# A change to a kernel

A Trainium2 kernel in Tile for eight cores. Each change is traced through the code before it is run; then its result is given, and at the end why.

## The inputs

From the reference program:

~~~python
D_MODEL = 1024
BATCH = 1
SEQ = 512
DEPTH = 1
D_MIX = D_MODEL
D_SSM = D_MIX // 2
D_FNO = D_MIX - D_SSM
SSM_GROUP = 16
N_SSM_GROUPS = D_SSM // SSM_GROUP
SSM_STATE = 64
N_FOURIER_GROUPS = 4
FOURIER_GROUP = D_FNO // N_FOURIER_GROUPS
DT_MIN = 1e-3
DT_MAX = 1e-1
PEER_HEADS = 8
PEER_NKEYS = 128
PEER_EXPERTS = PEER_NKEYS * PEER_NKEYS
PEER_TOPK = 16
PEER_QDIM = 256
PEER_HALF = PEER_QDIM // 2
PEER_BLOCK = 128
RMS_EPS = 1e-6
kernel_name = "hybrid_s5_fnet_peer_encoder_block"
~~~

The reference program's inputs, by name, type and shape, before any split over the cores:

~~~text
x: bfloat16 [1, 512, 1024]
norm1_g: bfloat16 [1, 1024]
w_in: bfloat16 [1, 1024, 1024]
ssm_a_re: bfloat16 [1, 2, 32, 64]
ssm_a_im: bfloat16 [1, 2, 32, 64]
ssm_log_step: bfloat16 [1, 2, 32]
ssm_b_re: bfloat16 [1, 2, 32, 64, 16]
ssm_b_im: bfloat16 [1, 2, 32, 64, 16]
ssm_c_re: bfloat16 [1, 2, 32, 16, 64]
ssm_c_im: bfloat16 [1, 2, 32, 16, 64]
ssm_d: bfloat16 [1, 32, 16]
w_glu: bfloat16 [1, 512, 512]
w_fourier: bfloat16 [1, 4, 128, 128]
w_out: bfloat16 [1, 1024, 1024]
norm2_g: bfloat16 [1, 1024]
w_query: bfloat16 [1, 1024, 2048]
sub_keys: bfloat16 [1, 8, 2, 128, 128]
expert_u: bfloat16 [1, 16384, 1024]
expert_v: bfloat16 [1, 16384, 1024]
final_g: bfloat16 [1024]
~~~

## The kernel

This version passes the check below. Parts that the changes do not touch are left out, as marked.

~~~python
import math
import ml_dtypes
import numpy as np
import concourse.bass as bass
from concourse import mybir
A = mybir.AluOpType
AF = mybir.ActivationFunctionType
BF = mybir.dt.bfloat16
F32 = mybir.dt.float32
U32 = mybir.dt.uint32
ET = mybir.EngineType
U16 = mybir.dt.uint16
# ... lines 13 to 19 left out
def input_shard_spec():
    return {
# ... lines 22 to 30 left out
        "w_query": (None, None, ALL8),
        "sub_keys": (None, ALL8, None, None, None),
# ... lines 33 to 35 left out
def _consts():
    bf = ml_dtypes.bfloat16
    n = np.arange(128)
    cc = np.cos(2 * np.pi * np.outer(n, n) / 128) / 16
    sc = np.sin(2 * np.pi * np.outer(n, n) / 128) / 16
    ew = np.zeros((128, 240))
    ew[np.arange(16), 112 + np.arange(16)] = 1.0
    e4 = (n[None, :] % 4 == n[:, None]).astype(np.float32)
    cbf = np.concatenate([np.eye(128), cc, sc, ew, e4], axis=1).astype(bf)
    tab = np.zeros((128, 4, 2, 512))
    s = np.arange(512)
    for lo in range(2):
        for tau in range(4):
            t = np.arange(64) * 8 + 2 * tau + lo
            ang = 2 * np.pi * (np.outer(t, s) % 512) / 512
            tab[lo * 64:(lo + 1) * 64, tau, 0] = np.cos(ang) / 16
            tab[lo * 64:(lo + 1) * 64, tau, 1] = -np.sin(ang) / 16
    tab = tab.astype(bf)
    kidx = np.zeros((4, 82))
    torder = np.array([0, 2, 4, 6, 1, 3, 5, 7])
    for d in range(2):
        for q in range(2):
            k = np.arange(9) if d == 0 else 8 - np.arange(9)
            w = 7 - torder if d == 0 else torder
            kidx[d * 2 + q] = np.concatenate([k, w, [1], 8 * np.arange(64)])
# ... lines 61 to 75 stand in the diff
    def bc(ap, dim, shape):
        return ap.unsqueeze(dim).to_broadcast(shape)
    def pe_t(o, i, idn):
        T.transpose(o, i, idn)
    with (
        nc.allow_non_contiguous_dma(reason="small parameter loads"),
        nc.allow_low_precision(reason="bf16 operands"),
        tc.sbuf_pool(name="sb", bufs=1) as sp,
        tc.tile_pool(name="ps", bufs=2, space=PSUM) as pp,
        tc.tile_pool(name="dr", bufs=1, space=bass.MemoryType.DRAM) as dp,
        tc.manual_schedule(engines={ET.PE, ET.Activation, ET.DVE, ET.Pool}),
    ):
        def ps_tp():
            return pp.tile([128, 1024], BF, name="tp", tag="tp")
        def ps_mm():
            return pp.tile([128, 512], F32, name="mm", tag="mm")
        def ps_acc(dt=F32):
            return pp.tile([128, 512 if dt == F32 else 1024], dt, name="acc", tag="acc", bufs=4)
        def warm(n):
            w_ = ps_acc()
            for _ in range(n):
                T.matmul(w_[:, 0:512], lhsT=ident, rhs=cbf[:, 0:512], start=True, stop=True)
        class Region:
            def __init__(self, off, size):
                self.off, self.end = off, off + size
                self.cur = off
            def tile(self, name, shape, dt=F32):
                n = SIZE[dt]
                for d in shape[1:]:
                    n *= d
                n = (n + 31) // 32 * 32
                assert self.cur + n <= self.end, (name, self.cur + n - self.end)
                t_ = sp.tile(shape, dt, name=name, offset=self.cur)
                self.cur += n
                return t_
            def sub(self, size):
                r = Region(self.cur, size)
                self.cur += size
                assert self.cur <= self.end
                return r
            def again(self):
                return Region(self.off, self.end - self.off)
# ... lines 118 to 124 stand in the diff
        h2T = mem.tile("h2T", [128, 8, 64], BF)
# ... lines 126 to 132 stand in the diff
            mem.sub(16 * K), mem.sub(8 * K), mem.sub(8 * K), mem.sub(8 * K))
        rM = mem
        x2d = dp.tile([64, 1024], F32, name="x2d")
        bm = rH.tile("bm", [128, 4, 2, 2, 128], BF)
        cm = rH.tile("cm", [128, 4, 2, 2, 128], BF)
        xT = rV.tile("xT", [128, 4, 8, 128], BF)
        win_s = rV.tile("win_s", [128, 8, 64], BF)
        win_f = rV.tile("win_f", [128, 8, 128], BF)
        winT = rV.tile("winT", [128, 1024], BF)
        W = rV.tile("W", [128, 8, 192], BF)
        rWt = rV.sub(4 * 2304)
        wtmp = [rWt.tile(f"w{i}", [128, 4, 9, 16]) for i in range(4)]
        wc = rV.tile("wc", [128, 4, 2, 8, 16], BF)
        rVa = rV.sub(4 * K + 640)
        rVc = rQ.again()
        U = [rU.tile(f"U{i}", [128, 4, 1024], BF) for i in range(4)]
        wq = rS.tile("wq", [128, 8, 256], BF)
        sk = rS.tile("sk", [128, 2, 128], BF)
        skT = rS.tile("skT", [128, 2, 128], BF)
        wout = rW.tile("wout", [128, 8, 1024], BF)
        wglu = rG.tile("wglu", [64, 8, 512], BF)
        tab = rT.tile("tab", [128, 4, 2, 512], BF)
        x_sb = rX.tile("x_sb", [128, 4, 1024], BF)
        xown = rM.tile("xown", [128, 512], BF)
        rMr = rM.sub(3 * K + 512)
        rMt = rM.sub(2 * K)
        lsr = rM.tile("lsr", [128, 4], BF)
        are = rM.tile("are", [128, 4], BF)
# ... lines 161 to 168 stand in the diff
        for g in range(2):
            src = ins["ssm_log_step"][0].rearrange("d (q g) -> g d q", g=2)[g]
            (nc.scalar, nc.sync)[g].dma_start(
                out=lsr[g * 64:(g + 1) * 64, :].rearrange("p (d q) -> p d q", d=2),
                in_=bc(src, 0, [64, 2, 2]),
            )
        for eng, t_, nm in ((nc.sync, aim, "ssm_a_im"), (nc.gpsimd, are, "ssm_a_re")):
            eng.dma_start(
                out=t_[:].rearrange("p (d q) -> p d q", d=2),
# ... lines 178 to 191 stand in the diff
                nc.sync.dma_start(out=x_sb[lo * 64:(lo + 1) * 64, 2 * th_:2 * th_ + 2, :],
# ... lines 193 to 205 stand in the diff
        load_x(1)
        for g in range(2):
            nc.sync.dma_start(out=dv[g * 64:g * 64 + 16], in_=ins["ssm_d"][0].rearrange("g c -> c g"))
        for i in range(4):
            nc.sync.dma_start(out=tab[:, i], in_=tab_d[:, i])
        ue = ins["expert_u"][0].rearrange("(b i p) d -> b i p d", p=128, i=4)
        def after(dma, inst):
            tc.add_manual_dep(dma.ins, inst.ins.name,
                              mybir.DependencyInfo(mybir.DependencyClass.Sync, mybir.DependencyReason.DATA),
                              reason="keeps the DMA queues free for an exchange")
        def load_u(b, inst=None):
            for i in range(4):
                d_ = nc.sync.dma_start(out=U[b][:, i, :], in_=ue[b, i])
                if inst is not None:
                    after(d_, inst)
# ... lines 221 to 228 stand in the diff
        for dh in range(2):
            nc.sync.dma_start(
# ... lines 231 to 246 stand in the diff
        st = rM.tile("st", [128, 4, 2, 64], BF)
        V.memset(bm[:], 0.0)
        V.memset(cm[:], 0.0)
        V.memset(st[:], 0.0)
        step = rM.tile("step", [128, 4])
        ar = rM.tile("ar", [128, 4])
        at = rM.tile("at", [128, 4])
# ... lines 254 to 260 stand in the diff
        V.tensor_tensor(out=mag[:], in0=bc(ar[:], 2, [128, 4, 20]), in1=kix[:, :, 0:20], op=A.mult)
        V.scalar_tensor_tensor(out=at[:], in0=aim[:], scalar=1.0 / (2 * math.pi), in1=step[:],
                               op0=A.mult, op1=A.mult)
        S.activation(mag[:], mag[:], AF.Exp)
        S.activation(ztab[:, 1:2], ztab[:, 0:1], AF.Sin)
        def trig(reg, lo_, n):
            an = reg.tile(f"an{n}", [128, 2, 4, n])
            rnd = reg.tile(f"rnd{n}", [128, 2, 4, n])
            return (
                lambda e: e.tensor_tensor(out=an[:, 0], in0=bc(at[:], 2, [128, 4, n]),
                                          in1=kix[:, :, lo_:lo_ + n], op=A.mult),
                lambda e: e.tensor_scalar(out=an[:, 1], in0=an[:, 0], scalar1=0.25, scalar2=None, op0=A.add),
                lambda e: e.tensor_scalar(out=rnd[:], in0=an[:], scalar1=MAGIC, scalar2=MAGIC, op0=A.add,
                                          op1=A.subtract),
                lambda e: e.tensor_tensor(out=an[:], in0=an[:], in1=rnd[:], op=A.subtract),
                lambda dst: S.activation(dst[:], an[:], AF.Sin, scale=6.2831845),
            )
        trs = rM.tile("trs", [128, 2, 4, 18])
        trr = rMr.tile("trr", [128, 2, 4, 64])
        ts_ = trig(rVa.again(), 0, 18)
        tr_ = trig(rVc, 18, 64)
        for f in tr_[:2]:
            f(P)
        ts_[0](V)
        V.tensor_tensor(out=den[:, 0], in0=are[:], in1=are[:], op=A.mult)
        V.tensor_tensor(out=tm[:], in0=aim[:], in1=aim[:], op=A.mult)
        ts_[1](V)
        V.tensor_tensor(out=den[:, 0], in0=den[:, 0], in1=tm[:], op=A.add)
        ts_[2](V)
        V.reciprocal(den[:, 0], den[:, 0])
        ts_[3](V)
        ts_[4](trs)
        V.tensor_tensor(out=ari[:, 0], in0=are[:], in1=den[:, 0], op=A.mult)
        V.tensor_tensor(out=ari[:, 1], in0=aim[:], in1=den[:, 0], op=A.mult)
        ss = rM.tile("ss", [128, 4])
        rst = rM.tile("rst", [128, 4])
        junk = rMt.again().tile("junk", [128, 1024], BF)
        def xt(tau, tpx):
            for a in range(8):
                pe_t(tpx[:, a * 128:(a + 1) * 128], x_sb[:, tau, a * 128:(a + 1) * 128], ident)
            return lambda e: e(out=xT[:, tau].rearrange("p a t -> p (a t)"), in_=tpx[:])
        def sq(tau):
            S.activation(junk[:], x_sb[:, tau, :], AF.Square, accum_out=ss[:, tau:tau + 1])
        warm(4)
        xev0 = xt(0, ps_acc(BF))
        xev1 = xt(1, ps_acc(BF))
        sq(0)
# ... lines 308 to 324 stand in the diff
        pw = rM.tile("pw", [128, 2, 4, 18])
        npw = rM.tile("npw", [128, 2, 4, 9])
        V.tensor_tensor(out=pw[:, 1], in0=mag[:, :, 0:18], in1=trs[:, 0], op=A.mult)
        V.tensor_tensor(out=pw[:, 0], in0=mag[:, :, 0:18], in1=trs[:, 1], op=A.mult)
        t1 = rM.tile("t1", [128, 4, 4])
        cc_ = rM.tile("cc_", [128, 3, 4])
        V.tensor_tensor(out=t1[:, 1], in0=pw[:, 1, :, 17], in1=ari[:, 1], op=A.mult)
        V.tensor_tensor(out=t1[:, 3], in0=pw[:, 1, :, 17], in1=ari[:, 0], op=A.mult)
        V.scalar_tensor_tensor(out=t1[:, 0], in0=pw[:, 0, :, 17], scalar=-1.0, in1=ari[:, 0], op0=A.add, op1=A.mult)
        V.scalar_tensor_tensor(out=t1[:, 2], in0=pw[:, 0, :, 17], scalar=-1.0, in1=ari[:, 1], op0=A.add, op1=A.mult)
        V.tensor_tensor(out=cc_[:, 0], in0=t1[:, 0], in1=t1[:, 1], op=A.add)
        V.tensor_tensor(out=cc_[:, 2], in0=t1[:, 3], in1=t1[:, 2], op=A.subtract)
        V.tensor_tensor(out=cc_[:, 1], in0=t1[:, 2], in1=t1[:, 3], op=A.subtract)
        bb = rM.tile("bb", [128, 2, 4, 16])
        tb = rM.tile("tb", [128, 2, 4, 16])
        V.tensor_tensor(out=bb[:], in0=br[:], in1=cc_[:, 0].unsqueeze(1).unsqueeze(3).to_broadcast([128, 2, 4, 16]),
                        op=A.mult)
        V.tensor_tensor(out=tb[:], in0=br[:, ::-1], in1=bc(cc_[:, 1:3], 3, [128, 2, 4, 16]), op=A.mult)
        V.tensor_scalar(out=npw[:], in0=pw[:, :, :, 0:9], scalar1=-1.0, scalar2=None, op0=A.mult)
        V.tensor_tensor(out=bb[:], in0=bb[:], in1=tb[:], op=A.add)
        def outer(eng, o, scal, mat, n):
            eng.tensor_tensor(
                out=o, in0=bc(scal, 3, [128, 4, n, 16]), in1=bc(mat, 2, [128, 4, n, 16]), op=A.mult
            )
# ... lines 349 to 361 stand in the diff
        for ri in range(2):
            pe_t(tpc[:, ri * 128:(ri + 1) * 128], cl[:, ri].rearrange("p a b -> p (a b)"), ident)
        for h in range(2):
            V.tensor_tensor(out=W[:, 4 * h:4 * h + 4, 64:192], in0=w2ps[h][:].rearrange("p (a c) -> p a c", a=4),
                            in1=bc(g1[:, 4 * h:4 * h + 4], 2, [128, 4, 128]), op=A.mult)
        xev2(V.tensor_copy)
        rVb = rVa.again()
        csel = rVb.tile("csel", [128, 2, 4, 16])
        for g in range(2):
            V.tensor_copy(
                out=csel[g * 64:(g + 1) * 64],
                in_=tpc[g * 64:(g + 1) * 64, 0:256].rearrange(
                    "p (r a g c) -> p r a g c", r=2, g=2, c=16)[:, :, :, g, :],
            )
        V.tensor_tensor(out=wc[:, :, 1], in0=w3, in1=w4, op=A.add)
        xev3(V.tensor_copy)
        sq(2)
        sq(3)
        V.tensor_scalar(out=rst[:], in0=ss[:], scalar1=1.0 / 1024, scalar2=1e-6, op0=A.mult, op1=A.add)
# ... lines 381 to 383 left out
        outer(P, v3[:], npw[:, 1], csel[:, 0], 9)
        P.tensor_tensor(out=rst[:], in0=rst[:], in1=mhalf[:], op=A.pow)
        outer(P, v4[:], npw[:, 0], csel[:, 1], 9)
        P.tensor_tensor(out=clm[:, :, 1], in0=v3[:], in1=v4[:], op=A.add)
        tr_[3](V)
        zs = rM.tile("zs", [128, 2, 2, 4, 16], BF)
        zc = rM.tile("zc", [128, 4, 128], BF)
        zps = [ps_mm(), ps_mm()]
        def z(tau):
            zp = zps[tau // 2][:, (tau % 2) * 192:(tau % 2) * 192 + 192]
            for a in range(8):
                T.matmul(zp, lhsT=xT[:, tau, a, :], rhs=W[:, a, :], start=a == 0, stop=a == 7)
# ... lines 396 to 399 left out
        def zcev(tau):
            zp = zps[tau // 2][:, (tau % 2) * 192:(tau % 2) * 192 + 192]
            S.activation(zc[:, tau, :], zp[:, 64:192], AF.Copy, scale=rst[:, tau:tau + 1])
        def bmt(g):
            tpp = ps_tp()
            sl = slice(g * 64, (g + 1) * 64)
            for i in range(16):
                dq, ri, lo = i // 4, (i // 2) % 2, i % 2
                pe_t(tpp[sl, i * 64:(i + 1) * 64],
                     wc[sl, dq, ri, lo * 4:lo * 4 + 4, :].rearrange("p t c -> p (t c)"), ident[sl, sl])
            src = tpp[sl, :].rearrange("p (a k) -> p a k", k=64)
            dst = bm[sl, :, :, :, sl].rearrange("p a r l k -> p (a r l) k")
            if g:
                V.tensor_copy(out=dst, in_=src)
            else:
                S.copy(out=dst, in_=src)
        z(0)
        z(1)
        outer(V, v1[:], pw[:, 0, :, 0:9], csel[:, 0], 9)
        zev(0)
        zev(1)
        bmt(0)
        z(2)
        outer(V, v2[:], pw[:, 1, :, 0:9], csel[:, 1], 9)
        bmt(1)
        z(3)
        tr_[4](trr)
        zev(2)
        zev(3)
# ... lines 429 to 435 stand in the diff
        p1, p2, ws, rbc = [rXa.tile(nm, [128, 4, 2, 64]) for nm in ("p1", "p2", "ws", "rbc")]
# ... lines 437 to 443 stand in the diff
        P.tensor_copy(out=rbc[:].rearrange("p a r n -> p a (r n)"), in_=bc(mag[:, :, 19], 2, [128, 4, 128]))
# ... lines 445 to 455 stand in the diff
                for ri in range(2):
                    dq = 2 * d + q
                    o = xps[:, (dq * 2 + ri) * 64:(dq * 2 + ri) * 64 + 64]
                    for lo in range(2):
                        r = uT[:, q, lo, :] if d == 0 else uT[:, q, lo, ::-1]
                        T.matmul(o, lhsT=bm[:, dq, ri, lo, :], rhs=r, start=lo == 0, stop=lo == 1)
        fps = ps_mm()
        def four(tau):
            for cs in range(2):
                T.matmul(fps[64:128, :], lhsT=zc[:, tau, cs * 64:(cs + 1) * 64], rhs=tab[:, tau, cs, :],
                         start=tau == 0 and cs == 0, stop=tau == 3 and cs == 1)
        four(0)
        kps = [ps_acc(), ps_acc()]
        for g in range(4):
            q, g2_ = g % 2, g // 2
            if g == 2:
                four(1)
            sl = slice(g2_ * 64, (g2_ + 1) * 64)
            def lh(d, ri):
                return bbh[sl, ri, 2 * d + q, :]
            def rh(d, ri, k0, k1):
                return clm[sl, 2 * d + q, ri, k0:k1, :].rearrange("p k c -> p (k c)")
            o = kps[g2_][0:16, q * 256:q * 256 + 240]
            for ri in range(2):
                T.matmul(o[:, 128:240], lhsT=lh(0, ri), rhs=rh(0, ri, 1, 8), start=ri == 0, stop=ri == 1)
# ... lines 481 to 494 stand in the diff
                P.tensor_copy(
                    cm[g * 64:(g + 1) * 64, 2 * d:2 * d + 2, :, g, :],
                    clm[g * 64:(g + 1) * 64, 2 * d:2 * d + 2, :, k0:k0 + 8, :].rearrange(
                        "p q r k c -> p q r (k c)"))
        rWm = rWt.again()
        ysb = rWm.tile("ysb", [64, 8, 4, 16], BF)
        mix = rWm.tile("mix", [128, 8, 64], BF)
        mixT = rWm.tile("mixT", [128, 8, 64], BF)
        tt_ = rMt.again().tile("tt_", [128, 2, 2, 2, 128], BF)
        tps = [ps_acc(), ps_acc()]
        for g in range(2):
            for q in range(2):
                for lo in range(2):
                    col = (lo * 2 + g) * 128
                    for tau in range(4):
                        blk = g * 4 + tau
                        w0 = (7 - 2 * tau - lo) * 16
                        T.matmul(tps[q][:, col:col + 128],
                                 lhsT=cbf[0:16, 384 + 112 - blk * 16:384 + 240 - blk * 16],
                                 rhs=kb[:, 2 * g + q, w0:w0 + 128],
                                 start=tau == 0, stop=tau == 3)
        four(2)
        four(3)
        for q in range(2):
            S.copy(out=tt_[:, q].rearrange("p l g k -> p (l g k)"), in_=tps[q][:])
        xv4 = xps[:].rearrange("p (a r n) -> p a r n", a=4, r=2)
        cosb = bc(cosr, 2, [128, 4, 2, 64])
        V.tensor_tensor(out=p1[:], in0=xv4, in1=cosb, op=A.mult)
        V.tensor_tensor(out=p2[:, :, 0, :], in0=xv4[:, :, 1, :], in1=sinr, op=A.mult)
        V.scalar_tensor_tensor(out=p2[:, :, 1, :], in0=xv4[:, :, 0, :], scalar=-1.0, in1=sinr,
                               op0=A.mult, op1=A.mult)
        V.tensor_tensor(out=p1[:], in0=p1[:], in1=p2[:], op=A.add)
        V.tensor_tensor_scan(out=ws[:].rearrange("p a r n -> p (a r n)"),
                             data0=rbc[:].rearrange("p a r n -> p (a r n)"),
                             data1=p1[:].rearrange("p a r n -> p (a r n)"),
                             initial=0.0, op0=A.mult, op1=A.add)
        q1 = p1
        q2 = p2
# ... lines 533 to 539 stand in the diff
        V.tensor_tensor(out=st[:, 2:4, :, 62::-1].rearrange("p a r n -> p (a r) n"),
# ... lines 541 to 546 stand in the diff
            for d in range(2):
                for ri in range(2):
                    T.matmul(o, lhsT=st[:, 2 * d + q, ri, :],
                             rhs=cm[:, 2 * d + q, ri].rearrange("p g k -> p (g k)"),
                             start=d == 0 and ri == 0, stop=False)
        for q in range(2):
            o = yps[q][0:64, 0:256]
            for lo in range(2):
                T.matmul(o, lhsT=uT[:, q, lo, :], rhs=tt_[:, q, lo].rearrange("p g k -> p (g k)"),
# ... lines 556 to 562 stand in the diff
        mixv = mix[0:64].rearrange("p s (c t) -> p s c t", t=8)
        S.copy(out=mixv[:, :, :, 0:4], in_=tpy[0][0:64, 0:256].rearrange("p (t s c) -> p s c t", t=4, s=8))
        V.tensor_copy(out=mixv[:, :, :, 4:8],
                               in_=tpy[1][0:64, 0:256].rearrange("p (t s c) -> p s c t", t=4, s=8))
        with tc.collective(replica_groups=G8, shared_outs=[mixT[:]], sems=1) as cc:
# ... lines 568 to 578 stand in the diff
        sg = rMr2.tile("sg", [128, 4, 64], BF)
        y2 = rMr2.tile("y2", [128, 4, 64], BF)
        f2 = rMr2.tile("f2", [128, 4, 64], BF)
        for g in range(2):
            gs = slice(g * 64, g * 64 + 64)
            V.tensor_copy(out=y2[gs], in_=mixT[0:64, g::2, :])
            P.tensor_copy(out=f2[gs], in_=mixT[64:128, g::2, :])
        gps = ps_mm()
        for j in range(4):
            for r in range(8):
                T.matmul(gps[:, j * 64:(j + 1) * 64], lhsT=wglu[:, r, j * 128:(j + 1) * 128],
                         rhs=mixT[0:64, r, :], start=r == 0, stop=r == 7)
        S.activation(sg[:].rearrange("p j t -> p (j t)"), gps[:, 0:256], AF.Tanh, scale=0.5)
        V.tensor_scalar(out=sg[:], in0=sg[:], scalar1=0.5, scalar2=0.5, op0=A.mult, op1=A.add)
        V.tensor_tensor(out=y2[:], in0=sg[:], in1=y2[:], op=A.mult)
        ops = [ps_mm(), ps_acc()]
        def proj(src, c0, nh):
            for j in range(4):
                for dh in range(2):
                    n0 = dh * 512 + nh * 256
                    T.matmul(ops[nh][dh * 64:(dh + 1) * 64, 0:256], lhsT=src[:, j, :],
                             rhs=wout[:, c0 + j, n0:n0 + 256], start=c0 + j == 4, stop=c0 + j == 3)
        proj(f2, 4, 0)
        proj(f2, 4, 1)
        proj(y2, 0, 0)
        proj(y2, 0, 1)
        s2 = rM.tile("s2", [128, 2])
        jk2 = rMr2.tile("jk2", [128, 512], BF)
        for nh in range(2):
# ... lines 608 to 622 stand in the diff
        h2x = [rHa.tile(f"h2x{i}", [128, 8, 4, 64], BF) for i in range(2)]
        def h2a(a):
            return h2x[a % 4 // 2][:, :, a // 4 * 2 + a % 2, :]
        h2Tv = h2T[:].rearrange("p (i h j) t -> p i h j t", i=2, h=2)
        V.tensor_scalar(out=h2n[:], in0=x2[:], scalar1=r2[:], scalar2=None, op0=A.mult)
        tph = [ps_tp(), ps_tp()]
        for j in range(4):
            pe_t(tph[j // 2][:, j % 2 * 128:(j % 2 + 1) * 128], h2n[:, j * 128:(j + 1) * 128], ident)
        for i in range(2):
# ... lines 632 to 649 stand in the diff
        ve = ins["expert_v"][0].rearrange("(i p) d -> i p d", p=128)
        for i in range(16):
            after(nc.sync.dma_start(out=Vs[:, i, :], in_=ve[i]), h2dep)
        tps_ = ps_tp()
        for b in range(2):
            pe_t(tps_[:, b * 128:(b + 1) * 128], sk[:, b, :], ident)
        V.tensor_copy(out=skT[:].rearrange("p b k -> p (b k)"), in_=tps_[:, 0:256])
        gfp = ps_mm()
        T.matmul(gfp[0:64, 0:256], lhsT=cbf[0:4, 624:688], rhs=gf4[:], start=True, stop=True)
        S.copy(out=gfin[:], in_=gfp[0:64, 0:256])
        qT = rX.again().tile("qT", [128, 2, 512], BF)
        qps = [ps_mm(), ps_mm()]
        aord = (0, 1, 4, 5, 2, 3, 6, 7)
        for i in range(2):
            for b in range(2):
                for a in aord[4 * i:4 * i + 4]:
                    T.matmul(qps[b][:].rearrange("p (r t) -> p r t", r=8), lhsT=wq[:, a, b * 128:(b + 1) * 128],
                             rhs=h2a(a), start=a == 0, stop=a == 7)
        V.tensor_copy(out=qT[:, 0, :], in_=qps[0][:])
        S.copy(out=qT[:, 1, :], in_=qps[1][:])
        scp = [ps_acc(), ps_acc()]
        for m in range(4):
            for b in range(2):
                c0 = (m % 2 * 2 + b) * 128
                T.matmul(scp[m // 2][:, c0:c0 + 128], lhsT=qT[:, b, m * 128:(m + 1) * 128], rhs=skT[:, b, :],
                         start=True, stop=True)
        iot = rS.again().tile("iot", [128, 128, 16], BF)
        P.iota(iot[:], pattern=[[1, 128], [0, 16]], base=0, channel_multiplier=0,
# ... lines 678 to 680 left out
        def pre(e):
            pps = ps_mm()
            for a in range(8):
                T.matmul(pps[:].rearrange("p (r t) -> p r t", r=8), lhsT=UT[:, a, e * 128:(e + 1) * 128],
# ... lines 685 to 692 left out
        for half in range(2):
            V.scalar_tensor_tensor(
                out=E[:, half * 4:half * 4 + 4, :].bitcast(U32),
                in0=scp[half][:].bitcast(U32).rearrange("p (a k) -> p a k", a=4),
                scalar=0xFFFFFF80, in1=bc(kiota[:], 1, [128, 4, 128]),
# ... lines 698 to 713 left out
        V.tensor_scalar(out=iu[:], in0=M[:, :, 0, :].bitcast(U32), scalar1=127, scalar2=22,
                        op0=A.bitwise_and, op1=A.logical_shift_left)
        V.tensor_scalar(out=ju[:], in0=M[:, :, 1, :].bitcast(U32), scalar1=127, scalar2=15,
                        op0=A.bitwise_and, op1=A.logical_shift_left)
        V.tensor_scalar(out=iu[:], in0=iu[:], scalar1=1 << 29, scalar2=None, op0=A.bitwise_or)
        off = 0
        for a0, na, nb in SEGS:
            sl = slice(off, off + na * nb)
            V.tensor_tensor(out=C[:, :, sl].rearrange("p h (a b) -> p h a b", b=nb),
                            in0=bc(M[:, :, 0, a0:a0 + na], 3, [128, 4, na, nb]),
                            in1=bc(M[:, :, 1, 0:nb], 2, [128, 4, na, nb]), op=A.add)
            V.tensor_tensor(out=PL[:, :, sl].rearrange("p h (a b) -> p h a b", b=nb),
                            in0=bc(iu[:, :, a0:a0 + na], 3, [128, 4, na, nb]),
                            in1=bc(ju[:, :, 0:nb], 2, [128, 4, na, nb]), op=A.bitwise_or)
# ... lines 728 to 735 left out
        V.tensor_tensor(out=dd[:], in0=C[:], in1=TT[:, :, 0:1].to_broadcast(cs_), op=A.subtract)
# ... lines 737 to 741 left out
        V.tensor_tensor(out=mk[:], in0=C[:], in1=TT[:, :, 15:16].to_broadcast(cs_), op=A.is_ge)
        V.tensor_tensor(out=dn[:], in0=th[:], in1=mk[:], op=A.mult)
        Z = lt("Z", [128, 4])
        V.tensor_reduce(out=Z[:], in_=dn[:], axis=mybir.AxisListType.X, op=A.add)
        V.reciprocal(Z[:], Z[:])
        gb = lt("gb", cs_, BF)
        V.tensor_tensor(out=gb[:], in0=dn[:], in1=bc(Z[:], 2, cs_), op=A.mult)
        gu = lt("gu", cs_, U32)
        V.tensor_copy(out=gu[:], in_=gb[:].bitcast(U16))
        V.tensor_tensor(out=PL[:], in0=PL[:], in1=gu[:], op=A.bitwise_or)
        PM = lt("PM", cs_)
        V.tensor_tensor(out=PM[:], in0=PL[:].bitcast(F32), in1=mk[:], op=A.mult)
# ... lines 754 to 757 left out
        V.tensor_scalar(out=lu[:, 0], in0=Lu, scalar1=22, scalar2=127, op0=A.logical_shift_right,
                        op1=A.bitwise_and)
        V.tensor_scalar(out=lu[:, 1], in0=Lu, scalar1=15, scalar2=127, op0=A.logical_shift_right,
                        op1=A.bitwise_and)
        V.tensor_scalar(out=lu[:, 2], in0=Lu, scalar1=0x7FFF, scalar2=None, op0=A.bitwise_and)
        lb = lt("lb", [128, 3, 64], BF)
        V.tensor_copy(out=lb[:, 0:2], in_=lu[:, 0:2])
        V.tensor_copy(out=lb[:, 2].bitcast(U16), in_=lu[:, 2])
# ... lines 766 to 770 left out
        for mp in range(2):
            tpl = ps_tp()
            for m2 in range(2):
                for c in range(3):
                    o = (m2 * 3 + c) * 128
                    pe_t(tpl[0:16, o:o + 128], lbv[:, c, mp * 2 + m2, :], ident)
            (S.copy if mp else V.tensor_copy)(
# ... lines 778 to 797 left out
        def hot(k):
            ob = ob2[k % 2]
            ts = slice(k * 16, (k + 1) * 16)
            V.tensor_tensor(out=ob[:], in0=bc(KT[:, 1, ts], 1, shp), in1=iot[:], op=A.is_equal)
            V.tensor_tensor(out=oa[:], in0=bc(KT[:, 0, ts], 1, shp), in1=iot[:], op=A.is_equal)
            V.tensor_tensor(out=og[k % 2][:], in0=oa[:], in1=bc(KT[:, 2, ts], 1, shp), op=A.mult)
        def gmm(k, half):
            ob = ob2[k % 2]
            for t4 in (half, 2 + half):
                if t4 < 2:
                    gp = ps_acc()[:].rearrange("p (t i) -> p t i", t=4)
                else:
                    gp = pp.tile([128, 4, 128], F32, name="gp", tag="tp")[:]
                for t in range(4):
                    T.matmul(gp[:, t, :], lhsT=ob[:, :, t4 * 4 + t], rhs=og[k % 2][:, :, t4 * 4 + t],
                             start=True, stop=True)
                S.copy(out=gs_[k][:, :, t4 * 4:t4 * 4 + 4], in_=gp.rearrange("p t i -> p i t"))
# ... lines 815 to 823 left out
        def gate_mul(k, e4):
            es = slice(e4 * 4, e4 * 4 + 4)
# ... lines 826 to 858 left out
        def vmm(k, vps, e0, e1):
            for e in range(e0, e1):
                for dh in range(2):
                    T.matmul(vps[dh][:], lhsT=act[:, k, e, :],
                             rhs=Vs[:, e, dh * 512:(dh + 1) * 512], start=e == 0, stop=e == 15)
        def reduce_out(k, vps):
            part = parts[k]
            S.copy(out=part[:, 0:512], in_=vps[0][:])
            V.tensor_copy(out=part[:, 512:1024], in_=vps[1][:])
            with tc.collective(replica_groups=G8, shared_outs=[red[k][:]], shared_ins=[part[:]], sems=1) as cc:
                (sem,) = cc.sems
                n = cc.remote_dma_broadcast_einops(
                    red[k][:], part[:], remote_sem=sem, reduce="R (S h) (a n) -> S (h a) n",
                    op=A.add, sizes={"h": 16, "a": 4})
                cc.wait_inc(sem, n, acquire=[red[k][:]], acquire_for_writing=[part[:]])
        def final(k):
            sm = rF[k % 2].again()
            xo = sm.tile(f"xo{k}", [64, 256], F32)
            s3 = sm.tile(f"s3{k}", [64, 1], F32)
            r3 = sm.tile(f"r3{k}", [64, 1], F32)
            fo = sm.tile(f"fo_{k}", [64, 256], BF)
            V.tensor_tensor(out=xo[:], in0=x2f[:, k, :], in1=red[k][:], op=A.add)
# ... lines 881 to 887 stand in the diff
            with tc.collective(replica_groups=G8, shared_outs=[fo_all[k][:]], sems=1) as cc:
                (sem,) = cc.sems
                n = cc.remote_dma_broadcast_einops(fo_all[k][:], fo[:], remote_sem=sem,
                                                   repeat="R p f -> S p R f")
                cc.wait_inc(sem, n, acquire=[fo_all[k][:]])
            nc.sync.dma_start(
                out=out.rearrange("(r k h) (a n) -> k (h a) r n", r=8, k=4, n=256)[k], in_=fo_all[k][:])
        S.activation(ztab[:, 1:2], ztab[:, 0:1], AF.Sqrt)
        for k in range(4):
            vps = [ps_acc(), ps_acc()]
            vmm(k, vps, 0, 11)
            if k:
                final(k - 1)
            vmm(k, vps, 11, 16)
            reduce_out(k, vps)
        final(3)
~~~

## The check

Each version is built for the chip and then run in the instruction-level simulator with its race detector on. The run must end, and the outputs must be finite and agree with the reference within bounds. A version can fail by a data race, a semaphore race, a deadlock, NaN or inf, wrong values, a read of memory that it has not written, or a refusal by the build. The simulator fills memory that was never written with NaN and refuses most reads of bytes that still belong to an earlier tile. Tile gives a tile its slot at its first write; tiles of one tag take their slots in the order in which the code first writes them, while other ready work may be reordered; a deadlock over slots is found when the kernel is built.

## Change 1, to the kernel above

~~~diff
--- before.py
+++ after.py
@@ -61,15 +61,16 @@
     kidx = np.broadcast_to(kidx.reshape(1, -1), (128, 328))
     pm = (n[:, None] % 64 == n[None, :] % 64) / 1024.0
     bo = (n[:, None] // 4 == n[None, :] // 4) / 1024.0
-    cf = np.concatenate([kidx, pm, bo], axis=1).astype(np.float32)
-    return cbf, tab, cf
+    cf = np.concatenate([pm, bo[:, :64]], axis=1).astype(np.float32)
+    return cbf, tab, cf, kidx.astype(bf)
 def kernel(tc, ins, outs):
     nc = tc.nc
     V, P, S, T = nc.vector, nc.gpsimd, nc.scalar, nc.tensor
-    cbf_np, tab_np, cf_np = _consts()
+    cbf_np, tab_np, cf_np, ck_np = _consts()
     cbf_d = nc.inline_tensor(cbf_np, name="c_bf")
     tab_d = nc.inline_tensor(tab_np, name="c_tab")
     cf_d = nc.inline_tensor(cf_np, name="c_f")
+    ck_d = nc.inline_tensor(ck_np, name="c_k")
     x = ins["x"][0]
     out = outs[0][0]
     SIZE = {BF: 2, F32: 4, U32: 4}
@@ -118,7 +119,8 @@
         mem = Region(0, 207 * 1024 + 864)
         K = 1024
         cbf = mem.tile("cbf", [128, 752], BF)
-        cf = mem.tile("cf", [128, 584])
+        cf = mem.tile("cf", [128, 192])
+        ck = mem.tile("ck", [128, 328], BF)
         ident = cbf[:, 0:128]
         ut_off = mem.cur
         UT = mem.tile("UT", [128, 8, 2048], BF)
@@ -126,7 +128,6 @@
         x2 = mem.tile("x2", [128, 512])
         gfin = mem.tile("gfin", [64, 256], BF)
         mhalf = mem.tile("mhalf", [128, 4])
-        g2 = mem.tile("g2", [128, 8], BF)
         kiota = mem.tile("kiota", [128, 128], U32)
         rH, rV, rU, rQ, rS, rW, rG, rT, rX = (
             mem.sub(8 * K), mem.sub(32 * K), mem.sub(32 * K), mem.sub(36 * K), mem.sub(5 * K),
@@ -161,8 +162,10 @@
         aim = rM.tile("aim", [128, 4], BF)
         br = rM.tile("br", [128, 2, 4, 16], BF)
         cl = rM.tile("cl", [128, 2, 2, 64], BF)
-        dv = rM.tile("dv", [80, 4], BF)
-        g1 = rM.tile("g1", [128, 8], BF)
+        dv = rM.tile("dv", [128, 4], BF)
+        grow = rM.tile("grow", [16, 128], BF)
+        g12 = rM.tile("g12", [128, 16], BF)
+        g1, g2 = g12[:, 0:8], g12[:, 8:16]
         gf4 = rM.tile("gf4", [4, 256], BF)
         wf_raw = rM.tile("wf_raw", [128, 64], BF)
         ztab = rM.tile("ztab", [128, 2])
@@ -178,14 +181,14 @@
                 in_=ins[nm][0].rearrange("d (q g) p -> (g p) d q", g=2),
             )
         V.memset(ztab[:], 0.0)
+        V.memset(dv[:], 0.0)
         S.activation(ztab[:, 1:2], ztab[:, 0:1], AF.Exp)
-        nc.gpsimd.dma_start(out=cf[:, 0:328], in_=cf_d[:, 0:328])
+        nc.gpsimd.dma_start(out=ck[:], in_=ck_d[:])
         for ri, nm in ((0, "ssm_b_re"), (1, "ssm_b_im")):
             nc.gpsimd.dma_start(
                 out=br[:, ri].rearrange("p (d q) c -> p d q c", d=2),
                 in_=ins[nm][0].rearrange("d (q g) p c -> (g p) d q c", g=2),
             )
-        nc.gpsimd.dma_start(out=cf[:, 328:584], in_=cf_d[:, 328:584])
         xv = x.rearrange("(c tau lo) d -> lo c tau d", tau=4, lo=2)
         def load_x(th_):
             for lo in range(2):
@@ -193,13 +196,14 @@
                                   in_=xv[lo][:, 2 * th_:2 * th_ + 2, :])
         nc.sync.dma_start(out=cbf[:], in_=cbf_d[:])
         load_x(0)
+        for i, nm in enumerate(("norm1_g", "norm2_g")):
+            nc.sync.dma_start(out=grow[8 * i:8 * i + 8, :], in_=ins[nm][0].rearrange("(a p) -> a p", p=128))
         pid = nc.sync.partition_id()
         w_in = ins["w_in"][0].rearrange("(a p) c -> p a c", p=128)
         gpair = nc.s_assert_within((pid >> 1) * 128 + 512, 512, 896,
                                    skip_runtime_bounds_check_because="pid < 8")
         nc.sync.dma_start(out=win_f[:], in_=w_in[:, :, bass.ds(gpair, 128)])
         nc.sync.dma_start(out=wf_raw[:], in_=ins["w_fourier"][0, 0])
-        nc.sync.dma_start(out=g1[:], in_=ins["norm1_g"][0].rearrange("(a p) -> p a", p=128))
         nc.sync.dma_start(out=win_s[:], in_=w_in[:, :, bass.ds(pid * 64, 64)])
         for ri, nm in ((0, "ssm_c_re"), (1, "ssm_c_im")):
             nc.sync.dma_start(out=cl[:, ri, 0, :], in_=ins[nm][0].rearrange("d g c p -> (d g c) p"))
@@ -221,8 +225,8 @@
         load_u(0)
         load_u(1)
         nc.sync.dma_start(out=wglu[:], in_=ins["w_glu"][0].rearrange("(r p) c -> p r c", p=64))
+        nc.sync.dma_start(out=cf[:], in_=cf_d[:])
         nc.sync.dma_start(out=gf4[:], in_=ins["final_g"].rearrange("(a n) -> a n", n=256))
-        nc.sync.dma_start(out=g2[:], in_=ins["norm2_g"][0].rearrange("(a p) -> p a", p=128))
         for r2_ in range(4):
             nc.sync.dma_start(out=wout[:, r2_ * 2:r2_ * 2 + 2, :],
                               in_=ins["w_out"][0].rearrange("(a p) c -> p a c", p=128)[:, r2_ * 2:r2_ * 2 + 2, :])
@@ -231,16 +235,14 @@
                 out=xown[dh * 64:(dh + 1) * 64, :],
                 in_=x[bass.ds(pid * 64, 64), dh * 512:(dh + 1) * 512],
             )
-        nc.sync.dma_start(out=wq[:], in_=ins["w_query"][0].rearrange("(a p) c -> p a c", p=128))
-        nc.sync.dma_start(out=sk[:], in_=ins["sub_keys"][0, 0].rearrange("b k d -> k b d"))
-        def ut(n, evac):
+        def ut(n):
             e, x = n // 2 * 2, n % 2
             tpu_ = ps_acc(BF)
             for a in range(4):
                 for i in range(2):
                     pe_t(tpu_[:, (a * 2 + i) * 128:(a * 2 + i + 1) * 128],
                          U[e // 4][:, e % 4 + i, (x * 4 + a) * 128:(x * 4 + a + 1) * 128], ident)
-            evac(out=UT[:, 4 * x:4 * x + 4, e * 128:(e + 2) * 128], in_=tpu_[:].rearrange("p (a k) -> p a k", a=4))
+            return lambda evac: evac(out=UT[:, 4 * x:4 * x + 4, e * 128:(e + 2) * 128], in_=tpu_[:].rearrange("p (a k) -> p a k", a=4))
         P.memset(mhalf[:], -0.5)
         epst = rM.tile("epst", [128, 1])
         P.memset(epst[:], 1e-6)
@@ -254,7 +256,7 @@
         den = rM.tile("den", [128, 2, 4])
         tm = rM.tile("tm", [128, 4])
         ari = rM.tile("ari", [128, 2, 4])
-        kix = cf[:, 0:328].rearrange("p (a k) -> p a k", a=4)
+        kix = ck[:].rearrange("p (a k) -> p a k", a=4)
         mag = rM.tile("mag", [128, 4, 20])
         S.activation(step[:], lsr[:], AF.Exp)
         V.tensor_tensor(out=ar[:], in0=are[:], in1=step[:], op=A.mult)
@@ -308,17 +310,19 @@
         sq(1)
         cw_ps = ps_mm()
         cw = rM.tile("cw", [128, 128], BF)
-        tpw = ps_tp()
-        for a in range(8):
-            pe_t(tpw[:, a * 128:(a + 1) * 128], win_f[:, a, :], ident)
+        tpg = ps_tp()
+        pe_t(tpg[:, 0:16], grow[:], ident[0:16, 0:16])
+        tpw = [ps_tp(), ps_acc(BF)]
         T.matmul(cw_ps[:, 0:64], lhsT=cbf[:, 128:256], rhs=wf_raw[:], start=True, stop=True)
         T.matmul(cw_ps[:, 64:128], lhsT=cbf[:, 256:384], rhs=wf_raw[:], start=True, stop=True)
-        S.copy(out=winT[:], in_=tpw[:])
+        for a in range(8):
+            pe_t(tpw[a // 4][:, a % 4 * 128:(a % 4 + 1) * 128], win_f[:, a, :], ident)
         S.copy(out=cw[:], in_=cw_ps[:, 0:128])
+        S.copy(out=winT[:, 0:512], in_=tpw[0][:, 0:512])
         xev0(S.copy)
         xev1(S.copy)
-        warm(3)
-        w2ps = [ps_acc(), ps_acc()]
+        warm(2)
+        w2ps = [ps_mm(), ps_acc()]
         for a in range(8):
             T.matmul(w2ps[a // 4][:, (a % 4) * 128:(a % 4 + 1) * 128], lhsT=winT[:, a * 128:(a + 1) * 128], rhs=cw[:],
                      start=True, stop=True)
@@ -349,13 +353,14 @@
         w1, w2, w3, w4 = [t_[:, :, 0:8, :] for t_ in wtmp]
         outer(P, w3, pw[:, 0, :, 9:17], bb[:, 1], 8)
         outer(P, w4, pw[:, 1, :, 9:17], bb[:, 0], 8)
-        P.tensor_tensor(out=W[:, :, 0:64], in0=win_s[:], in1=bc(g1[:], 2, [128, 8, 64]), op=A.mult)
+        P.tensor_tensor(out=W[:, :, 0:64], in0=win_s[:], in1=bc(g1, 2, [128, 8, 64]), op=A.mult)
         outer(V, w1, pw[:, 0, :, 9:17], bb[:, 0], 8)
         outer(V, w2, pw[:, 1, :, 9:17], bb[:, 1], 8)
+        V.tensor_copy(out=g12[:], in_=tpg[:, 0:16])
+        V.tensor_copy(out=winT[:, 512:1024], in_=tpw[1][:, 0:512])
         V.tensor_tensor(out=wc[:, :, 0], in0=w1, in1=w2, op=A.subtract)
         tr_[2](V)
         V.tensor_copy(out=cl[:, :, 1, :], in_=cl[:, :, 0, :])
-        warm(2)
         xev2 = xt(2, ps_tp())
         xev3 = xt(3, ps_acc(BF))
         tpc = ps_tp()
@@ -429,7 +434,7 @@
         for tau in range(4):
             zcev(tau)
         S.activation(ztab[:, 1:2], ztab[:, 0:1], AF.Gelu)
-        ut(0, S.copy)
+        ut(0)(S.copy)
         cosr = trr[:, 1]
         sinr = trr[:, 0]
         rXa = rX.again()
@@ -437,7 +442,7 @@
         tpu = ps_tp()
         for q in range(2):
             pe_t(tpu[:, q * 128:(q + 1) * 128], zs[:, q].rearrange("p g t c -> p (g t c)"), ident)
-        ut(1, S.copy)
+        ut1 = ut(1)
         uT = rM.tile("uT", [128, 2, 2, 64], BF)
         V.tensor_copy(out=uT[:].rearrange("p q l c -> p (q l c)"), in_=tpu[:, 0:256])
         P.tensor_tensor(out=clm[:, :, 0], in0=v1[:], in1=v2[:], op=A.subtract)
@@ -445,11 +450,11 @@
         P.memset(rbc[:, :, :, 0:1], 0.0)
         bbh = rM.tile("bbh", [128, 2, 4, 16], BF)
         V.tensor_copy(out=bbh[:], in_=bb[:])
-        dgd = rM.tile("dgd", [80, 2, 16], BF)
+        dgd = rM.tile("dgd", [128, 2, 16], BF)
         for g in range(2):
-            d16 = slice(g * 64, g * 64 + 16)
-            V.tensor_tensor(out=dgd[d16], in0=bc(ident[d16, d16], 1, [16, 2, 16]),
-                            in1=bc(dv[d16].rearrange("p (q g) -> p g q", g=2)[:, g], 2, [16, 2, 16]), op=A.mult)
+            d64, d16 = slice(g * 64, g * 64 + 64), slice(g * 64, g * 64 + 16)
+            V.tensor_tensor(out=dgd[d64], in0=bc(ident[d64, d16], 1, [64, 2, 16]),
+                            in1=bc(dv[d64].rearrange("p (q g) -> p g q", g=2)[:, g], 2, [64, 2, 16]), op=A.mult)
         xps = ps_mm()
         for d in range(2):
             for q in range(2):
@@ -481,14 +486,15 @@
             for ri in range(2):
                 T.matmul(o[:, 0:112], lhsT=lh(1, ri), rhs=rh(1, ri, 1, 8), start=ri == 0, stop=ri == 1)
             d16 = slice(g2_ * 64, g2_ * 64 + 16)
-            T.matmul(o[:, 112:128], lhsT=ident[d16, d16], rhs=dgd[d16, q, :], start=True, stop=False)
+            T.matmul(o[:, 112:128], lhsT=ident[sl, d16], rhs=dgd[sl, q, :], start=True, stop=False)
             for ri in range(2):
                 T.matmul(o[:, 112:128], lhsT=lh(0, ri), rhs=rh(0, ri, 0, 1), start=False, stop=False)
                 T.matmul(o[:, 112:128], lhsT=lh(1, ri), rhs=rh(1, ri, 8, 9), start=False, stop=ri == 1)
         kb = rVb.tile("kb", [16, 4, 240], BF)
         for g in range(2):
-            S.activation(kb[:, 2 * g:2 * g + 2], kps[g][0:16, :].rearrange("p (q l) -> p q l", q=2)[:, :, 0:240],
-                         AF.Copy)
+            S.copy(out=kb[:, 2 * g:2 * g + 2], in_=kps[g][0:16, :].rearrange("p (q l) -> p q l", q=2)[:, :, 0:240])
+            if g == 0:
+                ut1(S.copy)
         for g in range(2):
             for d in range(2):
                 k0 = 1 - d
@@ -533,7 +539,7 @@
         V.tensor_tensor(out=q1[:], in0=ws[:], in1=cosb, op=A.mult)
         V.scalar_tensor_tensor(out=q2[:, :, 0, :], in0=ws[:, :, 1, :], scalar=-1.0, in1=sinr,
                                op0=A.mult, op1=A.mult)
-        V.tensor_tensor(out=q2[:, :, 1, :], in0=ws[:, :, 0, :], in1=sinr, op=A.mult)
+        P.tensor_tensor(out=q2[:, :, 1, :], in0=ws[:, :, 0, :], in1=sinr, op=A.mult)
         V.tensor_tensor(out=st[:, 0:2, :, 1:64].rearrange("p a r n -> p (a r) n"),
                         in0=q1[:, 0:2, :, 0:63].rearrange("p a r n -> p (a r) n"),
                         in1=q2[:, 0:2, :, 0:63].rearrange("p a r n -> p (a r) n"), op=A.add)
@@ -541,6 +547,7 @@
                         in0=q1[:, 2:4, :, 0:63].rearrange("p a r n -> p (a r) n"),
                         in1=q2[:, 2:4, :, 0:63].rearrange("p a r n -> p (a r) n"), op=A.add)
         S.activation(mix[64:128].rearrange("p s t -> p (s t)"), fps[64:128, :], AF.Copy)
+        ut(2)(S.copy)
         yps = [ps_mm(), ps_acc()]
         for q in range(2):
             o = yps[q][0:64, 0:256]
@@ -556,7 +563,6 @@
                          start=False, stop=lo == 1)
             S.activation(ysb[:, :, 2 * q:2 * q + 2, :].rearrange("p t g c -> p g t c"),
                          o.rearrange("p (g t c) -> p g t c", g=2, t=8), AF.Gelu)
-        ut(2, S.copy)
         tpy = [ps_tp(), ps_tp()]
         for t in range(8):
             pe_t(tpy[t // 4][0:64, t % 4 * 64:(t % 4 + 1) * 64], ysb[:, t].rearrange("p g c -> p (g c)"), ident[0:64, 0:64])
@@ -568,11 +574,13 @@
             (sem,) = cc.sems
             n = cc.remote_dma_broadcast_einops(mixT[:], mix[:], remote_sem=sem, rearrange="R p S f -> S p R f")
             cc.wait_inc(sem, n, acquire=[mixT[:]])
-        ut(3, V.tensor_copy)
-        ut(4, S.copy)
-        ut(5, V.tensor_copy)
-        ut(6, S.copy)
+        ut(3)(V.tensor_copy)
+        ut(4)(S.copy)
+        ut(5)(V.tensor_copy)
+        ut(6)(S.copy)
         e1dep = P.iota(kiota[:], pattern=[[1, 128]], base=0, channel_multiplier=0)
+        after(nc.sync.dma_start(out=wq[:], in_=ins["w_query"][0].rearrange("(a p) c -> p a c", p=128)), e1dep)
+        after(nc.sync.dma_start(out=sk[:], in_=ins["sub_keys"][0, 0].rearrange("b k d -> k b d")), e1dep)
         load_u(2, e1dep)
         load_u(3, e1dep)
         rMr2 = rMr.again()
@@ -608,15 +616,15 @@
             ns = slice(nh * 256, nh * 256 + 256)
             V.tensor_tensor(out=x2[:, ns], in0=ops[nh][:, 0:256], in1=xown[:, ns], op=A.add)
             S.activation(jk2[:, ns], x2[:, ns], AF.Square, accum_out=s2[:, nh:nh + 1])
-        ut(7, S.copy)
-        ut(8, S.copy)
+        ut(7)(S.copy)
+        ut(8)(S.copy)
         sps = ps_mm()
         for nh in range(2):
-            T.matmul(sps[:, 0:1], lhsT=cf[:, 328:456], rhs=s2[:, nh:nh + 1], start=nh == 0, stop=nh == 1)
+            T.matmul(sps[:, 0:1], lhsT=cf[:, 0:128], rhs=s2[:, nh:nh + 1], start=nh == 0, stop=nh == 1)
         r2 = rM.tile("r2", [128, 1])
         V.tensor_scalar(out=r2[:], in0=sps[:, 0:1], scalar1=1e-6, scalar2=None, op0=A.add)
-        ut(9, S.copy)
-        ut(10, S.copy)
+        ut(9)(S.copy)
+        ut(10)(S.copy)
         P.tensor_tensor(out=r2[:], in0=r2[:], in1=mhalf[:, 0:1], op=A.pow)
         h2n = rMr2.tile("h2n", [128, 512], BF)
         rHa = rH.again()
@@ -632,18 +640,18 @@
             h2dep = V.tensor_tensor(
                 out=h2Tv[:, i],
                 in0=tph[i][:, 0:256].rearrange("p (j h t) -> p h j t", j=2, h=2),
-                in1=bc(g2[:].rearrange("p (h j) -> p h j", h=2)[:, :, 2 * i:2 * i + 2], 3, [128, 2, 2, 64]), op=A.mult)
+                in1=bc(g2.rearrange("p (h j) -> p h j", h=2)[:, :, 2 * i:2 * i + 2], 3, [128, 2, 2, 64]), op=A.mult)
         with tc.collective(replica_groups=G8, shared_outs=[h2x[0][:], h2x[1][:]], sems=2) as cc:
             ns = [cc.remote_dma_broadcast_einops(
                 h2x[i][:].rearrange("p r a t -> p r (a t)"), h2Tv[:, i].rearrange("p h j t -> p (h j t)"),
                 remote_sem=cc.sems[i], repeat="R p f -> S p R f") for i in range(2)]
             for i in range(2):
                 cc.wait_inc(cc.sems[i], ns[i], acquire=[h2x[i][:]])
-        ut(11, S.copy)
-        ut(12, V.tensor_copy)
-        ut(13, S.copy)
-        ut(14, V.tensor_copy)
-        ut(15, S.copy)
+        ut(11)(S.copy)
+        ut(12)(V.tensor_copy)
+        ut(13)(S.copy)
+        ut(14)(V.tensor_copy)
+        ut(15)(S.copy)
         for dh in range(2):
             after(nc.sync.dma_start(out=x2d[:, dh * 512:(dh + 1) * 512], in_=x2[dh * 64:(dh + 1) * 64, :]), h2dep)
         Vs = Region(rV.off, 32 * K).tile("Vs", [128, 16, 1024], BF)
@@ -881,7 +889,7 @@
             V.scalar_tensor_tensor(out=fo[:], in0=xo[:], scalar=1.0, in1=xo[:], op0=A.mult, op1=A.mult,
                                    accum_out=s3[:])
             fps_ = ps_mm()
-            T.matmul(fps_[0:64, 0:1], lhsT=cf[0:64, 456:520], rhs=s3[:], start=True, stop=True)
+            T.matmul(fps_[0:64, 0:1], lhsT=cf[0:64, 128:192], rhs=s3[:], start=True, stop=True)
             S.activation(r3[:], fps_[0:64, 0:1], AF.Sqrt, bias=epst[0:64, :])
             V.reciprocal(r3[:], r3[:])
             V.scalar_tensor_tensor(out=fo[:], in0=xo[:], scalar=r3[:], in1=gfin[:], op0=A.mult, op1=A.mult)
~~~

### Trace

1. Hunks in order.
 - `_consts`: kidx leaves `cf` and becomes bf16 `ck_np`. `cf` is now pm (128 columns) plus 64 columns of bo.
 - Memory: `cf` shrinks to [128, 192], `ck` [128, 328] BF is new, and the separate `g2` goes.
 - rM: `dv` becomes [128, 4]. `grow` [16, 128] and `g12` [128, 16] are new, and g1, g2 become views of `g12`.
 - DMAs: `V.memset(dv)`, the `ck` load, two `grow` loads; the g1 and g2 column loads go; `cf` moves to sync; wq and sk move behind `e1dep`.
 - `ut` returns its evacuation; `kix` reads `ck`.
 - Prologue: `tpg` (tag tp), `tpw` split over tp and acc, half of winT copied on ScalarE, `warm(2)`, `w2ps[0]` moved to tag mm.
 - W block: two VectorE copies are added, to `g12` and `winT[:, 512:1024]`; one `warm(2)` goes.
 - dgd widens to 64 rows per group; the ident matmul uses K = 64; kb uses `S.copy` with `ut1` between; one q2 multiply goes to GpSimd; ut(2) moves; cf slices are renumbered.

2. Constants. Do the new cf indices hit the right columns? Old pm was 328:456, new 0:128. Old `cf[0:64, 456:520]` was the first 64 columns of bo, new 128:192. Both agree with `np.concatenate([pm, bo[:, :64]])`. bf16 kidx: the largest value is 8 × 63 = 504, that is 63 shifted by three, which fits an eight-bit significand; k, w and 1 are small integers. All are exact. `.rearrange("p (a k)", a=4)` of 328 gives 82 as before.

3. Space. cf and g2 took 2336 + 32 bytes, while cf and ck now take 768 + 672 (656 padded). In rM, grow adds 256 and g12 takes the 32 bytes g1 had. The net is less memory, so no overflow comes from here.

4. Loading g. `grow[8 * i:8 * i + 8, :]` takes (a p) → a p, so row a of half i is g[128a : 128a+128]. The transpose `pe_t(tpg[:, 0:16], grow[:], ident[0:16, 0:16])` puts norm1 in columns 0:8 and norm2 in 8:16. Shapes [16, 128] → [128, 16] and bf16 to bf16 are right. The bytes reach SBUF only through `V.tensor_copy(out=g12[:], in_=tpg[:, 0:16])`. Where does that line stand against the readers of g1?

5. The W block in written order:
 - `outer(P, w3, ...)`, `outer(P, w4, ...)`
 - `P.tensor_tensor(out=W[:, :, 0:64], in0=win_s[:], in1=bc(g1, 2, [128, 8, 64]), op=A.mult)`
 - `outer(V, w1, ...)`, `outer(V, w2, ...)`
 - `V.tensor_copy(out=g12[:], in_=tpg[:, 0:16])`.

 g1 is `g12[:, 0:8]`. The removed DMA `out=g1[:]` was the earlier writer; no printed line writes g12 before the GpSimd multiply, and the name g12 is born in this change. The dependency tracking follows the access history in code order, so the multiply has no writer to wait on. The later VectorE copy instead becomes a write after that read. The multiply therefore reads 8 columns on 128 partitions of a tile that has not had its first write.

6. winT, the same question. `S.copy(out=winT[:, 0:512], in_=tpw[0][:, 0:512])` writes the first half. Then the loop `for a in range(8)` issues `lhsT=winT[:, a * 128:(a + 1) * 128]`. For a = 0 the columns are 0:128 and for a = 3 they are 384:512, both written. For a = 4 they are 512:640 and for a = 7 896:1024. Their only writer is `V.tensor_copy(out=winT[:, 512:1024], in_=tpw[1][:, 0:512])`, which stands after the loop, after the pw and bb block, and after w1 and w2. Again the copy is ordered behind the read, not ahead of it. The matmuls a = 4..7 into `w2ps[1]` load 512 columns nobody has written; winT sits in rV at its own offset and the printed code gives those bytes no earlier writer.

7. Could either be a race rather than an unwritten read? In both places the later write touches the same bytes as the earlier read, so it is held behind that read; the accesses are ordered, but in the wrong direction. `tc.manual_schedule` names these four engines, and nothing printed lets a write that stands later in the code feed an earlier read.

8. PSUM slots in the prologue. acc first writes: warm(4), xt(0), xt(1), `tpw[1]` fill four slots. warm(2) takes the first warm's slot, whose only accessors are PE matmuls. `w2ps[1]` can take a slot released by warm(2) or by xev0 on ScalarE. tp: tpg and `tpw[0]` hold both slots; xt(2) takes `tpw[0]`'s after the ScalarE copy. tpc needs tpg's or xt(2)'s slot, and the g12 copy on VectorE releases tpg before that without needing tpc. mm: cw_ps and `w2ps[0]` fill two, and zps follows once both have been read. No slot cycle appears.

9. Later acc use. `ut1` holds one acc slot, kps two; `tps[0]` takes a fourth. `tps[1]` waits for `kb` copy 0 or `ut1(S.copy)`, and both sit on ScalarE ahead of anything needing tps. It closes at `if g == 0: ut1(S.copy)`. ut(2) evacuates on ScalarE before yps is written, after the `tt_` copies free tps.

10. dgd. Rows 16 to 63 of each group are zero in `ident[d64, d16]`, and `V.memset(dv[:], 0.0)` precedes the dv DMA, so the products are finite. The matmul lhsT `ident[sl, d16]` is [64, 16] and rhs `dgd[sl, q, :]` is [64, 16]; rows beyond 16 add zero. Start partitions 0 and 64 are unchanged.

11. The q2 multiply on GpSimd: ws, sinr (trr) and q2 = p2 are all SBUF, which the Trainium skill's GPSIMD page allows, since only PSUM is barred. Its reader, the st add on VectorE, is a tracked cross-engine dependency. wq and sk are loaded behind `e1dep` and read only later, by qT and skT; both loads come first in code order.

12. Weighing. Two reads stand ahead of their only writers: winT[:, 512:1024] in the w2ps loop, then g1 in the W multiply. Each is certain, since code order rather than timing decides it. With memory never written holding NaN, the w2ps and W values could not be right, but the unwritten read itself comes first. NaN on the way, or a refusal when the unallocated g12 is read, are the nearest alternatives. The forecast is a failure by reading memory that was never written.

Verdict before the run: it reads memory that it has not written, or goes out of bounds (chance of passing: 3 in 100).

### Result

The version read memory that it had not written, or went out of bounds.

~~~text
concourse.bass_interp.WorkerFailure: Worker process crashed during simulation: 1 (exit code 1), 2 (exit code 1), 3 (exit code 1), 4 (exit code 1), 5 (exit code 1), 6 (exit code 1), 7 (exit code 1), 8 (exit code 1)
Worker 1 raised RuntimeError: Attempt to read data for sbuf tensor g12_145 (id: 46) accessed memory that's uninitialized
(The other workers' errors are in this exception's `raised`, and on stderr.)
~~~

## Trying a fix

Step 5 found it: Worker 1's message names `g12_145`, the `g12` that the GpSimd multiply into `W[:, :, 0:64]` reads before its copy. Step 6 names the same slip for `winT[:, 512:1024]`. Both VectorE copies have to stand before the `w2ps` loop, ahead of every reader.

~~~diff
--- before.py
+++ after.py
@@ -320,4 +320,6 @@
         S.copy(out=cw[:], in_=cw_ps[:, 0:128])
         S.copy(out=winT[:, 0:512], in_=tpw[0][:, 0:512])
+        V.tensor_copy(out=g12[:], in_=tpg[:, 0:16])
+        V.tensor_copy(out=winT[:, 512:1024], in_=tpw[1][:, 0:512])
         xev0(S.copy)
         xev1(S.copy)
@@ -357,6 +359,4 @@
         outer(V, w1, pw[:, 0, :, 9:17], bb[:, 0], 8)
         outer(V, w2, pw[:, 1, :, 9:17], bb[:, 1], 8)
-        V.tensor_copy(out=g12[:], in_=tpg[:, 0:16])
-        V.tensor_copy(out=winT[:, 512:1024], in_=tpw[1][:, 0:512])
         V.tensor_tensor(out=wc[:, :, 0], in0=w1, in1=w2, op=A.subtract)
         tr_[2](V)
~~~

Both halves of `winT` and all of `g12` now have writers ahead of their first readers. For their data the copies wait only for transposes already issued on the TensorE, and those need only DMA loads and free slots, so no cycle over slots should arise; `tpg` and `tpw[1]` are even released earlier in the code. The remaining risk is a second fault that the early stop hid, in the `ut1` order, `dgd` or the late `wq` load, but none shows in the printed lines. Chance of passing: 86 in 100.

The patched version passed the check.

The run confirms that no reader still comes before its copy; the patched version was not run on a chip. The patch cures the fault and keeps the change. The sentence of the try that both copies have to stand before the `w2ps` loop overstates one placement: `g12[:]` need only precede the multiply into `W[:, :, 0:64]`, not the `w2ps` loop. No run tested the `winT` copy's move alone.

## Why change 1 failed

The rule comes from the access history: a read depends on the writes traced before it, and a write traced later is ordered behind the read. Before the change, the DMA `out=g1[:]` stood ahead of the GpSimd multiply, and one full `S.copy(out=winT[:], in_=tpw[:])` stood ahead of the matmuls.

A chip would be harmed too (not run): `W[:, :, 0:64]` would be scaled by whatever those bytes held.

The trace in hindsight. Step 5 decided it. Step 6's fault is real from the code, but no run reported it; the patched version has neither. One step claims more than the code shows. Step 9: "ut(2) evacuates on ScalarE before yps is written". That is code order only; `yps` is written by TensorE, and no printed dependency holds those writes behind the ScalarE copy. The counts hold when recounted: 2336 and 32 bytes against 768 and 672, matmuls a = 4..7 over 512 columns, four acc slots filled before `warm(2)`. Steps 8 and 9 find no slot cycle, and this is borne out: a deadlock over slots is found when the kernel is built, and the failing version was built and reached the simulator. Step 12's order of the two reads was code order.

To carry over. When a change replaces a direct load by a transpose plus an engine copy, or splits one evacuation in two, check that each new copy stands in the code before every reader of those bytes, including readers through a renamed view such as `g1`.
